# A change to a kernel

A Trainium2 kernel in Tile. Each change is traced through the code before it is run; then its result is given, and at the end why.

## The inputs

From the reference program:

~~~python
D_MODEL = 1024
BATCH = 1
SEQ = 2048
DEPTH = 1
DEC_BATCH = 1
DEC_SEQ = 32
PAST_LEN = 128
CHUNK = 64
HEAD_DIM = 64
N_HEADS_A = 4
N_HEADS_B = 8
WIDTH_A = N_HEADS_A * 2 * HEAD_DIM
WIDTH_B = N_HEADS_B * HEAD_DIM
MIX_WIDTH = WIDTH_A + WIDTH_B
IN_COLS = 3 * WIDTH_A + 3 * WIDTH_B
D_FF = 4 * D_MODEL
D_PLE = 256
N_BUCKETS = 32
MAX_DISTANCE = 128
BAND_CHUNKS = 8
WINDOW_B = BAND_CHUNKS * CHUNK
BAND_LEN = WINDOW_B + CHUNK
REL_CLIP = 128
Q_BLOCK = 128
EPS = 1e-6
SUBLN_EPS = 1e-5
NEG = -1e30
kernel_name = "hymba_diff_band_stream_step"
_drawn_inputs = setup_inputs
def setup_inputs(seed: int = 0) -> dict:
    key = jax.random.key(seed)
    ks = jax.random.split(key, 32)
    f32 = jnp.float32
    nrm = lambda k, shape, s: jax.random.normal(k, shape, f32) * s
    cache_b_len = min(WINDOW_B, PAST_LEN)
    return {
        "x_prompt": nrm(ks[0], (BATCH, SEQ, D_MODEL), 1.0),
        "x_sample": nrm(ks[1], (DEC_BATCH, DEC_SEQ, D_MODEL), 1.0),
        "cache_a_k": nrm(ks[2], (DEPTH, DEC_BATCH, PAST_LEN, N_HEADS_A, 2, HEAD_DIM), 1.0),
        "cache_a_v": nrm(ks[3], (DEPTH, DEC_BATCH, PAST_LEN, N_HEADS_A, 2 * HEAD_DIM), 1.0),
        "cache_b_k": nrm(ks[4], (DEPTH, DEC_BATCH, cache_b_len, N_HEADS_B, HEAD_DIM), 1.0),
        "cache_b_v": nrm(ks[5], (DEPTH, DEC_BATCH, cache_b_len, N_HEADS_B, HEAD_DIM), 1.0),
        "p_prompt": nrm(ks[6], (DEPTH, BATCH, SEQ, D_PLE), 1.0),
        "p_sample": nrm(ks[7], (DEPTH, DEC_BATCH, DEC_SEQ, D_PLE), 1.0),
        "t5_table": nrm(ks[8], (N_BUCKETS, N_HEADS_A), 0.5),
        "g_attn": 1.0 + nrm(ks[9], (DEPTH, D_MODEL), 0.02),
        "w_in": nrm(ks[10], (DEPTH, D_MODEL, IN_COLS), D_MODEL ** -0.5),
        "lambda_q1": nrm(ks[11], (DEPTH, HEAD_DIM), 0.1),
        "lambda_k1": nrm(ks[12], (DEPTH, HEAD_DIM), 0.1),
        "lambda_q2": nrm(ks[13], (DEPTH, HEAD_DIM), 0.1),
        "lambda_k2": nrm(ks[14], (DEPTH, HEAD_DIM), 0.1),
        "subln_g": 1.0 + nrm(ks[15], (DEPTH, 2 * HEAD_DIM), 0.02),
        "band_table": nrm(ks[16], (DEPTH, 2 * REL_CLIP + 1, N_HEADS_B), 0.5),
        "out_norm_b": 1.0 + nrm(ks[17], (DEPTH, WIDTH_B), 0.02),
        "w_out": nrm(ks[18], (DEPTH, MIX_WIDTH, D_MODEL), MIX_WIDTH ** -0.5),
        "g_mlp": 1.0 + nrm(ks[19], (DEPTH, D_MODEL), 0.02),
        "w_up": nrm(ks[20], (DEPTH, D_MODEL, D_FF), D_MODEL ** -0.5),
        "w_down": nrm(ks[21], (DEPTH, D_FF, D_MODEL), D_FF ** -0.5),
        "w_ple_gate": nrm(ks[22], (DEPTH, D_MODEL, D_MODEL), D_MODEL ** -0.5),
        "w_ple_proj": nrm(ks[23], (DEPTH, D_PLE, D_MODEL), D_PLE ** -0.5),
        "g_final": 1.0 + nrm(ks[24], (D_MODEL,), 0.02),
    }
def setup_inputs(seed=0):
    import zlib
    import numpy as np
    out = dict(_drawn_inputs(seed))
    spreads = {}
    factors = {'lambda_k2': 3.428,
     'subln_g': 6.488,
     'out_norm_b': 5.487,
     'g_mlp': 3.777,
     'g_final': 2.847}
    for name, (base, spread) in spreads.items():
        noise = np.random.default_rng([zlib.crc32(name.encode()), seed]).standard_normal(out[name].shape)
        drawn = base * np.exp(spread * noise) if base else spread * noise
        out[name] = __import__('jax').numpy.asarray(drawn.astype(out[name].dtype))
    for name, factor in factors.items():
        out[name] = (out[name] * factor).astype(out[name].dtype)
    return out
~~~

## The kernel

This version passes the check below. Parts that the changes do not touch are left out, as marked.

~~~python
import math
from contextlib import ExitStack
from itertools import chain, islice
import numpy as np
import concourse.bacc as bacc
import concourse.bass as bass
import concourse.tile as tile
from concourse import mybir
from concourse.bass_utils import run_bass_kernel_spmd
from concourse.masks import make_identity
F32 = mybir.dt.float32
F32R = mybir.dt.float32r
# ... lines 13 to 15 left out
PSUM = bass.MemoryType.PSUM
P = 128
D = 1024
SP = 2048
SS = 32
T = SP + SS
PAST = 128
# ... lines 23 to 25 left out
DPLE = 256
# ... lines 27 to 30 left out
BLK = 544
# ... lines 32 to 37 left out
BN = {0: 512, 1: 512, 2: 512, 3: 544}
HALVES = [(0, 1), (2, 3)]
# ... lines 40 to 59 left out
MM = 2
# ... lines 61 to 69 left out
def drain(gen):
    for _ in gen:
        pass
def weave2(main, sides, at):
    n = 0
    for _ in main:
# ... lines 76 to 79 left out
    for side in sides:
        drain(side)
def weave(main, side, step, i=0, n=1):
    for _ in main:
        if i % step == 0:
            for _ in range(n):
                next(side, None)
        i += 1
    drain(side)
class Rings:
    def __init__(self, *rings):
        self.rings, self.i = rings, 0
    def tile(self, *args, **kw):
        pool, kw["tag"] = self.rings[self.i % len(self.rings)]
        self.i += 1
        return pool.tile(*args, **kw)
# ... lines 96 to 98 left out
    def tile(self, *args, bufs=1, **kw):
        return self.pool.tile(*args, bufs=max(bufs - self.cap, 1), **kw)
class Parts:
    def __init__(self, tiles, per):
        self.tiles, self.per = tiles, per
# ... lines 104 to 106 left out
class Sized:
    def __init__(self, pool, aw, whole=False):
        self.pool, self.aw, self.whole = pool, aw, whole
    def tile(self, *args, **kw):
        return self.pool.tile(*args, **kw)
class Kern:
    def __init__(self, tc, a):
# ... lines 114 to 116 left out
        self.nt = 3
        self.pieces = None
    def dma(self, dst, src):
        if dst.dtype == F32R:
            dst = dst.bitcast(F32)
        if src.dtype == F32R:
            src = src.bitcast(F32)
        return self.nc.sync.dma_start(dst, src)
    def pool_tt(self, out, a, b, op):
        nc = self.nc
        if len(out.shape) == 2:
            n = out.shape[1]
            m = -(-n // PW)
            for i in range(m):
                sl = slice(n * i // m, n * (i + 1) // m)
                nc.gpsimd.tensor_tensor(out[:, sl], a[:, sl], b[:, sl], op=op)
            return
        k, n = out.shape[1:]
# ... lines 135 to 139 left out
        for i in range(0, k, s):
            sl = slice(i, min(i + s, k))
            nc.gpsimd.tensor_tensor(out[:, sl], a[:, sl], b[:, sl], op=op)
    def split(self, hi, lo, raw, hi_eng="act", lo_eng="pool"):
        nc = self.nc
        if hi_eng == "act":
            nc.scalar.activation(hi, raw, AF.Copy)
        else:
            nc.vector.tensor_copy(hi, raw)
        if lo_eng == "pool":
            self.pool_tt(lo, raw, hi.bitcast(F32), ALU.subtract)
        else:
# ... lines 152 to 158 stand in the diff
            parts = []
            for x in range(2):
                parts.append(self.piece([n] + shape[1:]))
                self.split(*parts[x], raw[:, n * x : n * x + n], hi_eng, lo_eng)
            return tuple(Parts([p[i] for p in parts], n) for i in range(2))
        if pool is None:
            hi = self.wp.tile([P] + shape, F32R, tag="wh", bufs=3, name="wh")
            lo = self.wp.tile([P] + shape, F32R, tag="wl", bufs=3, name="wl")
        else:
            hi = pool.tile([P] + shape, F32R, tag="wh0", bufs=4, name="wh0")
            lo = pool.tile([P] + shape, F32R, tag="wl0", bufs=4, name="wl0")
        self.split(hi, lo, raw, hi_eng, lo_eng)
        return hi, lo
    def piece(self, shape):
        return [r.tile([P] + shape, F32R, name="piece") for r in self.pieces]
    def mm3(self, ps, terms, start=True, stop=True):
        nc = self.nc
        n = len(terms)
        for i, (lh, ll, rh, rl) in enumerate(terms):
            nc.tensor.matmul(ps, lh, rh, start=start and i == 0, stop=False)
            nc.tensor.matmul(ps, lh, rl, start=False, stop=False)
            nc.tensor.matmul(ps, ll, rh, start=False, stop=stop and i == n - 1)
    def rsqrt(self, pool, src, n, scale, eps, eng, tag="rs", np_=P, bufs=None, out=None, vtag=None):
        nc = self.nc
        v = pool.tile([P, n], F32, tag=vtag or tag + "v", bufs=bufs, name="rsv")[:np_]
        nc.scalar.activation(v, src, AF.Copy, scale=scale, bias=eps)
        y0 = pool.tile([P, n], F32, tag=tag + "y", bufs=bufs, name="rsy")[:np_]
        nc.scalar.activation(y0, v, AF.Ln)
        nc.scalar.activation(y0, y0, AF.Exp, scale=-0.5)
        eng.tensor_tensor(v, v, y0, op=ALU.mult)
        eng.tensor_tensor(v, v, y0, op=ALU.mult)
        eng.tensor_scalar(v, v, -0.5, 1.5, op0=ALU.mult, op1=ALU.add)
        out = y0 if out is None else out
        eng.tensor_tensor(out, y0, v, op=ALU.mult)
        return out
    def xsrc(self, t0, n):
        a = self.a
        if t0 < SP:
            return a["x_prompt"][0, t0 : t0 + n, :]
        return a["x_sample"][0, t0 - SP : t0 - SP + n, :]
    def consts(self, cp):
        nc, a = self.nc, self.a
        self.ident = cp.tile([P, P], F32, name="ident")
        make_identity(nc, self.ident)
        ones = cp.tile([P, P], F32, name="ones")
        nc.gpsimd.memset(ones, 1.0)
        self.ones = cp.tile([P, P], F32R, name="ones_r")
# ... lines 206 to 224 stand in the diff
        lv = wk.tile([P, 4, HD], F32, name="lv")
        for i, n in enumerate(("lambda_q1", "lambda_k1", "lambda_q2", "lambda_k2")):
            self.dma(lv[:, i], a[n].broadcast_to([P, HD]))
        pr = wk.tile([P, 2, HD], F32, name="lpr")
        nc.vector.tensor_tensor(pr[:, 0], lv[:, 0], lv[:, 1], op=ALU.mult)
        nc.vector.tensor_tensor(pr[:, 1], lv[:, 2], lv[:, 3], op=ALU.mult)
        s = wk.tile([P, 2], F32, name="lsum")
        nc.vector.tensor_reduce(s, pr, axis=AX.X, op=ALU.add)
        e = wk.tile([P, 2], F32, name="lexp")
        nc.scalar.activation(e, s, AF.Exp)
        self.nlam = cp.tile([P, 1], F32, name="nlam")
        nc.vector.tensor_tensor(self.nlam, e[:, 1:2], e[:, 0:1], op=ALU.subtract)
        nc.vector.tensor_scalar(self.nlam, self.nlam, -LAM_INIT, None, op0=ALU.add)
    def biases(self, wk, ps):
# ... lines 239 to 247 left out
        pa = ps.tile([P, 512], F32, tag="tp", name="pa")
# ... lines 249 to 251 left out
        nc.vector.tensor_scalar(va, va, va[:, 0:1], None, op0=ALU.subtract)
        vb = wk.tile([8, 768], F32, name="vb_row")
        for c0, n in ((0, 512), (512, 256)):
            pb = ps.tile([P, 512], F32, tag="tp", name="pb")
# ... lines 256 to 258 left out
        self.dba = self.dram([4, P * 384], F32, "dba")
        self.dbb = self.dram([8, P * 768], F32, "dbb")
        ra = self.dram([4, 384], F32, "ra")
        rb = self.dram([8, 768], F32, "rb")
        self.dma(ra, va)
        self.dma(rb, vb)
        for h in range(4):
            self.dma(
                self.dba[h].rearrange("(r c) -> r c", c=384), ra[h : h + 1].broadcast_to([P, 384])
            )
        for h in range(8):
            self.dma(
                self.dbb[h].rearrange("(r c) -> r c", c=768), rb[h : h + 1].broadcast_to([P, 768])
            )
    def dram(self, shape, dt, name):
        return self.dp.tile(shape, dt, name=name)
# ... lines 275 to 277 left out
        src = self.dba[h, 127 : 127 + P * 383].rearrange("(p c) -> p c", c=383)[:, :256]
        self.dma(t[:, 256:512], src)
        nc.gpsimd.memset(t[:, 0:256], 0.0)
        nc.gpsimd.memset(t[0:64, 448:512], NEG)
        return t
    def bias_b(self, pool, h):
        nc = self.nc
        t = pool.tile([P, 640], F32, tag="bb", bufs=2, name="bb")
        src = self.dbb[h, 127 : 127 + P * 767].rearrange("(p c) -> p c", c=767)[:, :640]
        self.dma(t, src)
        nc.gpsimd.memset(t[0:64, 576:640], NEG)
# ... lines 289 to 295 stand in the diff
        self.oT = self.dram([P, 8, T], F32, "oT")
# ... lines 297 to 303 stand in the diff
        self.rb[b] = sg.tile([P, BLK], F32, tag="rbt", bufs=3, name="rbt")
    def prep(self, b, acts, pp, mm, tag, first=None):
        nc = self.nc
        aH, aL = acts[b]
# ... lines 308 to 338 stand in the diff
                nc.tensor.transpose(rp[:, c0 % 512 : c0 % 512 + n], r.broadcast_to([n, P]), self.ident[:n, :n])
            late.append(spread)
            yield
        rp = mm.tile([P, 512], F32, tag=tag, name="rp")
        for f in late[:4]:
            f()
        nc.scalar.activation(self.rb[b][:, :512], rp, AF.Copy)
        if b == 3:
            rp = mm.tile([P, 512], F32, tag=tag, name="rp")
            late[4]()
            nc.scalar.activation(self.rb[b][:, 512 : 512 + SS], rp[:, :SS], AF.Copy)
    def ktok(self, b):
        if b < 3:
            return [(0, 512 * b, 512)]
        return [(0, 512 * b, 512), (512, SP + PAST, SS)]
    def vunits(self, grp, c, **kw):
        col = 1536 * grp + 1024 + 256 * c
        wv = self.a["w_in"][0][:, col : col + 256].rearrange("(k p) c -> p k c", p=P)
        return [self.wunit(wv[:, 4 * i : 4 * i + 4], [4, 256], **kw) for i in range(2)]
    def vtile(self, b, i, grp, c, u, acts, sg, mm):
        nc, a = self.nc, self.a
        dv = 128 if grp == 0 else 64
        vo_p, vo_s = (a["va_p"], a["va_s"]) if grp == 0 else (a["vb_p"], a["vb_s"])
        aH, aL = acts[b]
        c0, n = toks(b)[i]
        t0 = 512 * b + c0
        ps = mm.tile([P, 512], F32, tag="mm", name="vps")
        self.mm3(
            ps[:n, :256],
            [
                (aH[:, k, c0 : c0 + n], aL[:, k, c0 : c0 + n], u[k // 4][0][:, k % 4], u[k // 4][1][:, k % 4])
# ... lines 370 to 372 left out
        raw = sg.tile([P, 256], F32, tag="vraw", bufs=2, name="vraw")
        nc.scalar.activation(raw[:n], ps[:n, :256], AF.Copy, scale=self.rcol[:n, 4 * b + i : 4 * b + i + 1])
        hl = sg.tile([P, 256 // dv, 2, dv], F32R, tag="vhl", bufs=2, name="vhl")
        r3 = raw.rearrange("p (h d) -> p h d", d=dv)
        self.split(hl[:n, :, 0], hl[:n, :, 1], r3[:n], "dve", "dve")
        row = t0 if t0 < SP else t0 + PAST
        self.dma(
            self.vS[grp][row : row + n, 512 * c : 512 * c + 512],
# ... lines 381 to 388 left out
    def proj(self, half, grp, acts, sg, mm, tp, vs=range(2), gs=range(4)):
# ... lines 390 to 400 left out
        for g in gs:
            gi = 4 * grp + g
            for kind in range(2):
                col = base + 512 * kind + P * g
                wh, wl = self.wunit(W[:, col : col + P].rearrange("(k p) c -> p k c", p=P), [8, P])
                for b in half:
                    aH, aL = acts[b]
                    hi = sg.tile([P, BLK], F32R, tag="qh", bufs=2, name="qh")
                    lo = sg.tile([P, BLK], F32R, tag="ql", bufs=2, name="ql")
                    if kind == 1:
                        raw = sg.tile([P, BLK], F32, tag="kr", bufs=2, name="kr")
                    for s0, n in SUBS[b]:
                        ps = mm.tile([P, 512], F32, tag="mm", name="qps")
# ... lines 414 to 429 left out
                        else:
                            r_ = raw[:, s0 : s0 + n]
                            nc.vector.tensor_tensor(r_, ps[:, :n], rb, op=ALU.mult)
                        self.split(h_, l_, r_, "act", "pool")
                    if kind == 0:
                        for i, t in enumerate((hi, lo)):
# ... lines 436 to 439 left out
                            if b == 3:
                                self.dma(
                                    self.qS[gi, :, :, 8, i, :SS].rearrange("m r c -> (m r) c"), t[:, 512 : 512 + SS]
                                )
                        yield
                        continue
                    for i, t in enumerate((hi, lo)):
                        for c0, kc, n in self.ktok(b):
                            self.dma(self.kS[gi, i, :, kc : kc + n], t[:, c0 : c0 + n])
                    yield
                    def knat(b=b, g=g, raw=raw):
                        if grp == 0 or b == 3:
                            tps = tp.tile([P, 4, P], F32, tag="mm", name="ktp")
                            for i in range(4):
                                nc.tensor.transpose(tps[:, i], raw[:, i * P : i * P + P], self.ident)
                            kn = sg.tile([P, 4, P], F32, tag="kn", bufs=2, name="kn")
                            nc.scalar.activation(kn, tps, AF.Copy)
                            t0 = 512 * b if grp == 0 else 0
                            self.dma(
                                ko_p[t0 : t0 + 512, P * g : P * g + P].rearrange("(i p) c -> p i c", p=P), kn
                            )
                        if b == 3:
                            tps = tp.tile([P, 4, P], F32, tag="mm", name="ktp2")
                            nc.tensor.transpose(tps[:SS, 0], raw[:, 512:544], self.ident)
                            kn = sg.tile([P, 4, P], F32, tag="kn", bufs=2, name="kn2")
                            nc.scalar.activation(kn[:SS, 0], tps[:SS, 0], AF.Copy)
                            self.dma(ko_s[:, P * g : P * g + P], kn[:SS, 0])
                    if grp == 0 or b == 3:
                        late.append(knat)
        while late:
            late.pop(0)()
        yield
    def caches(self, sg, tp):
# ... lines 473 to 488 stand in the diff
                for g in range(4):
                    self.dma(
                        self.kS[4 * grp + g, i, :, SP : SP + PAST], t[:, P * g : P * g + P]
                    )
            for c in range(2):
                raw = sg.tile([P, 256], F32, tag="vraw", bufs=2, name="cvr")
                self.dma(raw, cv[:, 256 * c : 256 * c + 256])
                hl = sg.tile([P, nh // 2, 2, dv], F32R, tag="vhl", bufs=2, name="cvhl")
                r3 = raw.rearrange("p (h d) -> p h d", d=dv)
                self.split(hl[:, :, 0], hl[:, :, 1], r3, "dve", "pool")
                self.dma(
                    self.vS[grp][SP : SP + PAST, 512 * c : 512 * c + 512],
                    hl.rearrange("p a b d -> p (a b d)"),
                )
    def load_q(self, q, gi, ms, j, n=1):
        for d in range(2):
            dst = q[64 * d : 64 * d + 64]
            if j is None:
                for i, m in enumerate(ms):
                    self.dma(dst[:, i, :, :SS], self.qS[gi, m, :, 8, :, :SS])
# ... lines 509 to 517 left out
    def attn_a(self, js, pool, ps_s, ps_t, ps_o):
# ... lines 519 to 522 left out
        for g in range(4):
            ba = self.bias_a(pool, g)
            kts = [pool.tile([P, 2, 1024], F32R, tag="ka", bufs=2 if self.small else 3, name="ka") for _ in range(0, nk, 1024)]
            if last:
                ks = pool.tile([P, 2, PAST + SS], F32R, tag="ks", bufs=1, name="ks")
# ... lines 528 to 540 left out
    def attn_a_pair(self, g, j, ka, ba, pool, ps_s, ps_t, ps_o, late):
# ... lines 542 to 614 left out
        for c0 in range(0, len(kts), 4):
# ... lines 616 to 634 left out
            for qi, w in enumerate(ws):
# ... lines 636 to 639 left out
                tp = ps_t.tile([P, 4, P], F32, tag="tp", name="tpp")
# ... lines 641 to 669 left out
        nc.vector.scalar_tensor_tensor(os_, os_, self.g_sub, r, op0=ALU.mult, op1=ALU.mult)
# ... lines 671 to 722 left out
    def attn_b_pair(self, h, j, kt, v, kb, bb, q, t1, pool, ps_s, ps_t, ps_o, step, late):
# ... lines 724 to 732 left out
        for qi, t in enumerate(tiles):
# ... lines 734 to 748 left out
            def first(qi=qi, nr=nr, k0=k0, n=n, b0=b0, nb=nb, w=w, held=held):
                e = pool.tile([P, 640], F32, tag="e", bufs=4, name="eb")[:nr, :n]
                st = pool.tile([P, 5], F32, tag="st", bufs=4, name="stb")[:nr]
# ... lines 752 to 765 left out
                nc.vector.reciprocal(st[:, 2:3], st[:, 1:2])
                nc.scalar.activation(e, e, AF.Copy, scale=st[:, 2:3])
                return ins.ins
            def second(qi=qi, nr=nr, kts=kts, held=held, end=t is tiles[-1]):
# ... lines 770 to 773 left out
                for x0 in range(0, len(kts), 4):
                    ch = kts[x0 : x0 + 4]
                    tp = ps_t.tile([P, 4, P], F32, tag="tp", name="tpb")
                    for x, (i, kn) in enumerate(ch):
                        nc.tensor.transpose(
                            tp[:kn, x, :nr], e[:, P * (x0 + x) : P * (x0 + x) + kn], self.ident[:nr, :nr]
                        )
                    groups = [(0, len(ch), P)] if not samp else [(0, 1, P), (1, 1, SS)]
                    for a0, na, kn in groups:
                        sl = ch[0][0] - kfirst + a0
                        h_, l_ = (p[:kn, sl : sl + na, i, P * qi : P * qi + nr] for i in range(2))
                        s_ = tp[:kn, a0 : a0 + na, :nr]
                        nc.scalar.activation(h_, s_, AF.Copy)
                        nc.vector.tensor_tensor(l_, s_, h_.bitcast(F32), op=ALU.subtract)
# ... lines 788 to 791 left out
    def attn_b_out(self, samp, nq, spans, kfirst, kb, v, p, t1, ps_o):
        nc = self.nc
        o = ps_o.tile([P, 512], F32, tag="o", name="ob").rearrange("p (i c) -> p i c", i=2)
        if samp:
            order = [(0, P, 0, nq), (1, SS, 0, nq)]
        else:
            s0 = [i for i, _ in spans[0]]
            s1 = [i for i, _ in spans[1]]
            both = [i for i in s0 if i in s1]
            order = [(i, P, 0, 256) for i in both]
            order += [(i, P, 0, 128) for i in s0 if i not in s1]
            order += [(i, P, 128, 256) for i in s1 if i not in s0]
        for x, (i, kn, qa, qb) in enumerate(order):
            vt = v[:kn, (SP - kb) // P + i] if samp else v[:kn, i - kb // P]
            nc.tensor.matmul(
                o[:, :, qa:qb], vt, p[:kn, i - kfirst, :, qa:qb], start=x == 0, stop=x == len(order) - 1
            )
# ... lines 809 to 841 stand in the diff
        return t
    def onorm(self, b, wk, ps, tag, dst):
        nc = self.nc
        n, t0 = BN[b], 512 * b
        sq = wk.tile([P, BLK], F32, tag="acc", bufs=2, name="sqacc")[:, :n]
        for k in range(4, 8):
            raw = self.raw_o(wk, k, t0, n)
            if k == 4:
                nc.scalar.activation(sq, raw, AF.Square)
            else:
                nc.scalar.activation(raw, raw, AF.Square)
                self.pool_tt(sq, sq, raw, ALU.add)
        yield from self.colnorm2(sq, b, 1.0 / 512, wk, ps, tag, dst, [])
    def oload(self, b, wk, up, out):
        nc = self.nc
        n, t0 = BN[b], 512 * b
        if up.whole:
            oact = [up.tile([P, 8, up.aw], F32R, tag="act", name="oact") for _ in range(2)]
            oact = [[t[:, k, :n] for k in range(8)] for t in oact]
        else:
            oact = [[up.tile([P, up.aw], F32R, tag="u", name="ou")[:, :n] for k in range(8)] for _ in range(2)]
        out[b] = oact
        for k in range(8):
            if k == 4:
                r = wk.tile([P, BLK], F32, tag="r", bufs=2, name="rb")[:, :n]
                self.dma(r, self.rB[:, t0 : t0 + n])
            raw = self.raw_o(wk, k, t0, n)
            if k >= 4:
                nc.vector.scalar_tensor_tensor(
                    raw, raw, self.g_b[:, k - 4 : k - 3], r, op0=ALU.mult, op1=ALU.mult
                )
            self.split(oact[0][k], oact[1][k], raw, "act", "dve")
            yield
    def outproj(self, b, wk, oact, ps, acc):
        nc, a = self.nc, self.a
        n, t0 = BN[b], 512 * b
        W = a["w_out"][0]
        sq = wk.tile([P, BLK], F32, tag="acc", bufs=2, name="sqacc2")[:, :n]
        acc.append(sq)
        for d in range(8):
            wh, wl = self.wunit(W[:, P * d : P * d + P].rearrange("(k p) c -> p k c", p=P), [8, P])
            h = wk.tile([P, BLK], F32, tag="tmp", bufs=self.nt, name="hd")[:, :n]
            self.dma(h, self.xT[:, d, t0 : t0 + n])
            for s0, sn in SUBS[b]:
                p = ps.tile([P, 512], F32, tag="mm", name="ops")[:, :sn]
# ... lines 887 to 896 left out
            else:
                tmp = wk.tile([P, BLK], F32, tag="tmp", bufs=self.nt, name="tmp")[:, :n]
# ... lines 899 to 902 left out
    def cnorm(self, b, wk, act, out, r=None):
        nc = self.nc
        n, t0 = BN[b], 512 * b
# ... lines 906 to 911 left out
        for k in range(8):
            tmp = wk.tile([P, BLK], F32, tag="tmp", bufs=self.nt, name="tmp")[:, :n]
# ... lines 914 to 919 left out
    def cparts(self, b, wk, cs, out, r):
        nc = self.nc
        n, t0 = BN[b], 512 * b
# ... lines 923 to 926 left out
        for k in range(4):
            c = []
            for i in range(2):
                tmp = wk.tile([P, BLK], F32, tag="tmp", bufs=self.nt, name="tmp")[:, :n]
                kk = k + 4 * i
# ... lines 932 to 937 left out
            raw = {"b11": b11, "b21": b21, "b22": b22, "t3": b22, "t1": b12, "t2": b11, "t4": b21}
            def parts(*which):
# ... lines 940 to 948 left out
    def cstage(self, b, up, out, r):
        nc = self.nc
        n, t0 = BN[b], 512 * b
# ... lines 952 to 954 left out
        def parts(k, *which):
# ... lines 956 to 960 left out
        for k in range(4):
            c = []
            for i in range(2):
                tmp = up.tile([P, up.aw], F32, tag="u", name="ct")[:, :n]
                kk = k + 4 * i
# ... lines 966 to 989 left out
    def colnorm(self, *args):
        out = []
        drain(self.colnorm2(*args, out))
# ... lines 993 to 995 left out
        n, t0, subs = BN[b], 512 * b, SUBS[b]
# ... lines 997 to 1017 left out
    def mlp_up(self, ch, nf, blocks, st, wk, up, mm):
# ... lines 1019 to 1024 left out
        for f, b in order:
# ... lines 1026 to 1033 left out
            for s0, sn in SUBS[b]:
                ps = mm.tile([P, 512], F32, tag="mm", name="ups")[:, :sn]
# ... lines 1036 to 1039 left out
                r = wk.tile([P, BLK], F32, tag="tmp", bufs=self.nt, name="relu")[:, :sn]
# ... lines 1041 to 1044 left out
    def mlp_down(self, ch, nf, blocks, us, st, wk, mm):
# ... lines 1046 to 1048 left out
        for dh in range(nf):
# ... lines 1050 to 1055 left out
            for d in range(nd):
                dd = nd * dh + d
                for b in blocks:
                    h = st[b][0]
                    for s0, sn in SUBS[b]:
                        ps = mm.tile([P, 512], F32, tag="mm", name="dps")[:, :sn]
# ... lines 1062 to 1086 left out
        for _ in c:
# ... lines 1088 to 1091 left out
    def mlp7(self, b, hh, box, ops, wk, up, mm, md):
# ... lines 1093 to 1096 left out
        def downs(ch, us):
            for dh in range(2):
# ... lines 1099 to 1102 left out
                for d in range(4):
                    for s0, sn in SUBS[b]:
                        ps = md.tile([P, 512], F32, tag="mm", name="dps")[:, :sn]
# ... lines 1106 to 1121 left out
        def prod(out, more, w, x):
            ps = banks.tile([P, 512], F32, name="ups")[:, :m]
# ... lines 1124 to 1133 left out
        def tmp(name, w):
            return wk.tile([P, BLK], F32, tag="tmp", bufs=self.nt, name=name)[:, :w]
# ... lines 1136 to 1138 left out
                raws.append(self.rawp.tile([P, 4, 256], F32, bufs=2, name="wr"))
# ... lines 1140 to 1168 left out
        drain(g)
        h = hh.tile([P, 8, BLK], F32, tag="h", name="h")
# ... lines 1171 to 1173 left out
        for ch in range(DFF // (2 * P)):
            if ch > 0:
                w = {}
                drain(weights(ch, w, self.piece))
            us = []
            for f in range(2):
                us.append([up.tile([P, up.aw], F32R, tag="u", name=x)[:, :n] for x in ("uh", "ul")])
            r0, r1 = tmp("r0", n), tmp("r1", n)
            c11, c12, c21, c22 = r0[:, :m], r0[:, m:], r1[:, :m], r1[:, m:]
            t1 = prod(tmp("t1", m), None, w["a11"], "b11")
            prod(c11, t1, w["a12"], "b21")
            u2 = prod(tmp("u2", m), t1, w["s2"], "t2")
            next(prev, None)
            t5 = prod(tmp("t5", m), None, w["s1"], "t1")
            next(prev, None)
            u3 = prod(tmp("u3", m), u2, w["s3"], "t3")
# ... lines 1190 to 1198 left out
            drain(prev)
            prev = downs(ch, us)
            yield
        drain(prev)
    def gfin(self, pool):
        self.gf = pool.tile([P, D], F32, name="gf")
        self.dma(self.gf, self.a["g_final"].unsqueeze(0).broadcast_to([P, D]))
    def hparts(self, b, wk, up, out):
        n, t0 = BN[b], 512 * b
        hH, hL = [[up.tile([P, BLK], F32R, tag="u", name="hu")[:, :n] for k in range(8)] for _ in range(2)]
        out.append((hH, hL))
        for k in range(8):
            raw = wk.tile([P, BLK], F32, tag="tmp", bufs=self.nt, name="hraw")[:, :n]
            self.dma(raw, self.hS[:, k, t0 : t0 + n])
# ... lines 1213 to 1226 stand in the diff
            hc = [act.tile([P, 4, 272], F32R, tag="cs", name="hc").rearrange("p a b -> p (a b)") for _ in range(8)]
            hH, hL = [[hc[4 * i + k // 2][:, BLK * (k % 2) : BLK * (k % 2) + n] for k in range(8)] for i in range(2)]
        elif wk is None:
            hH = act.tile([P, 8, act.aw], F32R, tag="act", name="hH")
            hL = act.tile([P, 8, act.aw], F32R, tag="act", name="hL")
            hH, hL = [[t[:, k, :n] for k in range(8)] for t in (hH, hL)]
        else:
            hH, hL = [[up.tile([P, BLK], F32R, tag="u", name="hu")[:, :n] for k in range(8)] for _ in range(2)]
        if made is None:
            for k in range(8):
                self.split(hH[k], hL[k], h[:, k, :n], "act", "dve" if k % 2 else "pool")
        for dq in range(2):
# ... lines 1239 to 1241 left out
            for d4 in range(4):
                d = 4 * dq + d4
                wh, wl = self.wunit(Wg[:, P * d : P * d + P].rearrange("(k p) c -> p k c", p=P), [8, P])
                for s0, sn in SUBS[b]:
                    pg = md.tile([P, 512], F32, tag="mm", name="gps")[:, :sn]
# ... lines 1247 to 1250 left out
                    sg = (
                        up.tile([P, BLK], F32, tag="u", name="sig") if wk is None
                        else wk.tile([P, BLK], F32, tag="tmp", bufs=self.nt, name="sig")
                    )[:, :sn]
                    nc.scalar.activation(sg, pg, AF.Abs)
                    nc.scalar.activation(sg, sg, AF.Exp, scale=-1.0)
                    nc.scalar.activation(sg, sg, AF.Ln, bias=1.0)
                    end = b == 3 and d >= 6
                    nc.vector.scalar_tensor_tensor(sg, pg, 0.0, sg, op0=ALU.min, op1=ALU.subtract)
                    nc.scalar.activation(sg, sg, AF.Exp)
                    pq = md.tile([P, 512], F32, tag="mm", name="pps")[:, :sn]
                    self.mm3(
                        pq,
                        [
                            (
                                ph[:, k, P * d4 : P * d4 + P],
                                pl[:, k, P * d4 : P * d4 + P],
                                pT[0][k][:, s0 : s0 + sn],
                                pT[1][k][:, s0 : s0 + sn],
# ... lines 1270 to 1280 left out
    def final(self, b, h, up, fk, mm, md=None):
        nc, a = self.nc, self.a
        t0 = 512 * b
        sts, yns = {}, {}
        phased = md is not None
        def side(c0, tn, q):
# ... lines 1287 to 1290 left out
            st = sts[c0]
            yp = (md if phased and q == 1 else mm).tile([P, 512], F32, tag="mm", name="yp")
# ... lines 1293 to 1332 left out
        for c0, tn in toks(b):
            side(c0, tn, 0)
            side(c0, tn, 1)
            st = sts[c0]
# ... lines 1337 to 1339 left out
    def run(self):
        tc, nc, a = self.tc, self.nc, self.a
        with ExitStack() as top:
# ... lines 1343 to 1352 left out
            self.rawp = Rings((self.wp, "wr"))
# ... lines 1354 to 1357 left out
            mm = Rings((mz, "mm"), (mz, "mm"), (opened(mmx, "mmx", 1, PSUM), "mm"))
            tp = mm
            psx = ExitStack()
            ps_s = opened(psx, "pss", 4 - MM, PSUM, "right")
            ps_t = opened(psx, "pst", 2, PSUM, "right")
# ... lines 1363 to 1368 left out
            with ExitStack() as x:
                pp = opened(x, "pp0", 3, side="right")
                wv = opened(x, "wv0", 1, side="right")
                acts = {b: self.actpair() for b in HALVES[0]}
                for b in HALVES[0]:
# ... lines 1374 to 1377 left out
                ring = Rings((ps_s, "s"), (ps_t, "tp"))
                todo = [(b, i) for b in HALVES[0] for i in range(4)]
                gen = (y for b in HALVES[0] for y in self.prep(b, acts, pp, ring, "s", first if b == 0 else None))
# ... lines 1381 to 1383 left out
                units.append(self.vunits(0, 1, pool=wv))
                self.gains(cp)
                for b, i in todo:
                    for c in range(2):
                        self.vtile(b, i, 0, c, units[c], acts, sg, mm)
                    next(gen, None)
            ppx = ExitStack()
            pp = opened(ppx, "pp", 1)
            self.rawp = Rings((self.wp, "wr"), (opened(ppx, "wr3", 1), "wr"))
            with ExitStack() as x:
# ... lines 1394 to 1401 stand in the diff
                pool = opened(x, "a0", 1, side="right")
                for js in JA0:
                    self.attn_a(js, pool, ps_s, ps_t, ps_o)
            drain(self.proj((0,), 1, acts, sg, mm, tp))
            def lifted(gen):
                while True:
                    with tc.high_priority(tc.tile_snap_priority() - mark):
                        done = next(gen, self) is self
                    if done:
                        return
                    yield
            acts[2] = self.actpair()
            self.rows(2, sg)
            weave(self.proj((1,), 1, acts, sg, mm, tp), lifted(self.prep(2, acts, pp, mm, "mm")), 3)
            acts[3] = self.actpair()
# ... lines 1417 to 1419 left out
            for js in JB[: len(JB) // 2]:
                self.attn_b(js, bp, ps_s, ps_t, ps_o)
            weave(self.proj((2,), 1, acts, sg, mm, tp), lifted(self.prep(3, acts, pp, mm, "mm")), 3)
            ppx.close()
            self.rawp = Rings((self.wp, "wr"))
            self.caches(sg, tp)
            drain(self.proj((3,), 1, acts, sg, mm, tp))
            wqx = ExitStack()
            wq = opened(wqx, "wq", 1, side="right")
            for js in JB[len(JB) // 2 :]:
                self.attn_b(js, bp, ps_s, ps_t, ps_o)
            def proj_a():
                yield from self.proj(HALVES[1], 0, acts, sg, mm, tp, gs=range(GS))
                for b in HALVES[1]:
                    yield from self.proj((b,), 0, acts, sg, mm, tp, vs=(), gs=range(GS, 4))
            weave2(proj_a(), [self.onorm(b, wq, mm, "mm", self.rB) for b in HALVES[0]], ONP)
# ... lines 1436 to 1440 left out
            drain(self.oload(0, wq, actq, oa))
# ... lines 1442 to 1453 left out
            acc, cn, st = {}, {}, {}
# ... lines 1455 to 1459 left out
            with ExitStack() as x:
                oq = Sized(opened(x, "oq", 2), 512, True)
                weave(self.outproj(0, wk, oa[0], mm, acc[0]), self.oload(1, wk, oq, oa), 1, 0, OW)
                weave(self.outproj(1, wk, oa[1], mm, acc[1]), norms(0, actq, mm), 1, 1)
            hq = opened(sq_, "hq", 1)
            uq = Sized(opened(sq_, "uq", 8), 512)
            up = Sized(opened(top, "uh", 20, side="right"), BLK)
            oxs = ExitStack()
            ox = opened(oxs, "ox", 1, side="right")
            def hload(pool, w, b):
                h = pool.tile([P, 8, w], F32, tag="h", name="h")
                self.dma(h[:, :, : BN[b]], self.hS[:, :, 512 * b : 512 * b + BN[b]])
                return h
            for b in HALVES[0]:
                if b == 1:
                    drain(self.cnorm(1, wk, actq, cn))
                    drain(self.oload(2, ox, up, oa))
# ... lines 1477 to 1479 left out
                if b == 0:
                    next(m)
                    self.colnorm(acc[1][0], 1, 1.0 / D, wk, mm, "mm", self.rS)
                weave2(m, [self.onorm(i, wk, mm, "mm", self.rB) for i in HALVES[1]] if b == 0 else [], ONQ)
                if b == 0:
                    self.dma(self.hS[:, :, 512 * b : 512 * b + 512], h)
            drain(self.gate(1, h, uq, actq, mm))
# ... lines 1487 to 1489 left out
            md = opened(top, "md", 8 - MM, PSUM, "right")
            drain(self.final(1, h, uq, fk, mm))
            sq_.close()
            wpx.close()
            self.wp = opened(top, "wp4", 6)
            wx = opened(top, "wx", 2, side="right")
            self.sums = wx
            self.pieces = [Rings(*[(self.wp, t)] * 3, (wx, t)) for t in ("wh", "wl")]
            wk = opened(top, "wk4", 1, side="right")
            fk = opened(top, "fk4", 1, side="right")
            self.nt = 8
            self.rawp = Rings((self.wp, "wr"), (wk, "wr"))
            self.gfin(fk)
            cs = Sized(opened(top, "cs", 14, side="right"), None)
# ... lines 1504 to 1509 stand in the diff
                hp = self.hparts(0, wk, up, made)
                for _ in range(3):
                    next(g)
                    next(hp, None)
                r2 = self.colnorm(acc[2][0], 2, 1.0 / D, wk, mm, "mm", None)
                c = self.cparts(2, wk, cs, ops, r2)
# ... lines 1516 to 1522 stand in the diff
            weave(g, self.along(c, m), 1)
            f = self.final(0, h, up, fk, mm)
            for _ in range(2):
                next(m)
            h = box[0]
            r3 = self.colnorm(acc[3][0], 3, 1.0 / D, wk, mm, "mm", None)
            parts = {}
            weave(m, chain(f, self.cstage(3, up, parts, r3)), 1)
            g = self.gate(2, h, up, None, md, wk)
            next(g)
            self.cload(3, cs, ops, parts)
            box = []
            m = self.mlp7(3, hh[0], box, ops[3], wk, up, mm, md)
            weave(g, self.along(iter(range(3)), m), 1)
            f = self.final(2, h, up, fk, mm)
            for _ in range(2):
                next(m)
            h = box[0]
            weave(m, f, 1)
            g = self.gate(3, h, up, cs, md)
            f = self.final(3, h, up, fk, mm, md)
            for _ in range(5):
                next(g)
            for _ in range(3):
                next(g)
                next(f, None)
                next(f, None)
            drain(f)
OUTS = {
    "y_prompt": (1, SP, D),
    "y_sample": (1, SS, D),
    "ka_p": (SP, 512),
    "va_p": (SP, 512),
    "kb_p": (512, 512),
    "vb_p": (512, 512),
    "ka_s": (SS, 512),
    "va_s": (SS, 512),
# ... lines 1560 to 1569 stand in the diff
    for n, v in arrays.items():
        a[n] = nc.dram_tensor(n, v.shape, mybir.dt.from_np(v.dtype), kind="ExternalInput").ap()
    for n, s in OUTS.items():
        a[n] = nc.dram_tensor(n, s, F32, kind="ExternalOutput").ap()
    with tile.TileContext(nc, schedule_with_timeline_sim=True) as tc:
        Kern(tc, a).run()
    r = run_bass_kernel_spmd(nc, [arrays], core_ids=[0]).results[0]
    return (
        r["y_prompt"],
        r["y_sample"],
        r["ka_p"].reshape(1, 1, SP, 4, 2, HD),
        r["va_p"].reshape(1, 1, SP, 4, 2 * HD),
        r["kb_p"].reshape(1, 1, 512, 8, HD),
        r["vb_p"].reshape(1, 1, 512, 8, HD),
        r["ka_s"].reshape(1, 1, SS, 4, 2, HD),
        r["va_s"].reshape(1, 1, SS, 4, 2 * HD),
        r["kb_s"].reshape(1, 1, SS, 8, HD),
        r["vb_s"].reshape(1, 1, SS, 8, HD),
    )
~~~

## The check

Each version is built for the chip and then run in the instruction-level simulator with its race detector on. The run must end, and the outputs must be finite and agree with the reference within bounds. A version can fail by a data race, a semaphore race, a deadlock, NaN or inf, wrong values, a read of memory that it has not written, or a refusal by the build. The simulator fills memory that was never written with NaN and refuses most reads of bytes that still belong to an earlier tile. Tile gives a tile its slot at its first write; tiles of one tag take their slots in the order in which the code first writes them, while other ready work may be reordered; a deadlock over slots is found when the kernel is built.

## Change 1, to the kernel above

~~~diff
--- before.py
+++ after.py
@@ -152,7 +152,10 @@
             nc.vector.tensor_tensor(lo, raw, hi.bitcast(F32), op=ALU.subtract)
     def wunit(self, src, shape, hi_eng="act", lo_eng="pool", pool=None):
         nc = self.nc
-        raw = self.rawp.tile([P] + shape, F32, bufs=2, name="wr")
+        if pool is None:
+            raw = self.rawp.tile([P] + shape, F32, bufs=2, name="wr")
+        else:
+            raw = pool.tile([P] + shape, F32, tag="wr0", bufs=4, name="wr0")
         self.dma(raw, src)
         if self.pieces is not None:
             n = shape[0] // 2
@@ -206,19 +209,19 @@
         nc.vector.tensor_copy(self.ones, ones)
         def cols(name, ap, k):
             t = cp.tile([P, k], F32, name=name)
-            self.dma(t, ap.rearrange("(k p) -> p k", p=P))
+            self.dma(t, ap)
             return t
-        self.g_attn = cols("g_attn_s", a["g_attn"][0], 8)
+        self.g_attn = cols("g_attn_s", a["g_attn"], 8)
         self.rcol = cp.tile([P, 17], F32, name="rcol")
     def gains(self, cp):
         nc, a = self.nc, self.a
         def cols(name, ap, k):
             t = cp.tile([P, k], F32, name=name)
-            self.dma(t, ap.rearrange("(k p) -> p k", p=P))
+            self.dma(t, ap)
             return t
-        self.g_mlp = cols("g_mlp_s", a["g_mlp"][0], 8)
-        self.g_b = cols("g_b_s", a["out_norm_b"][0], 4)
-        self.g_sub = cols("g_sub_s", a["subln_g"][0], 1)
+        self.g_mlp = cols("g_mlp_s", a["g_mlp"], 8)
+        self.g_b = cols("g_b_s", a["out_norm_b"], 4)
+        self.g_sub = cols("g_sub_s", a["subln_g"], 1)
         nc.vector.tensor_scalar(self.g_sub, self.g_sub, 1.0 - LAM_INIT, None, op0=ALU.mult)
     def lam(self, cp, wk):
         nc, a = self.nc, self.a
@@ -289,7 +292,8 @@
         nc.gpsimd.memset(t[64:128, 0:64], NEG)
         return t
     def scratch(self):
-        self.xT = self.dram([P, 8, T], F32, "xT")
+        self.xT = self.a["x_t"]
+        self.pT = self.a["p_t"]
         self.qS = self.dram([8, 2, 64, 9, 2, 256], F32, "qS")
         self.kS = self.dram([8, 2, P, KC], F32, "kS")
         self.vS = [self.dram([KC, D], F32, "vSa"), self.dram([KC, D], F32, "vSb")]
@@ -297,7 +301,6 @@
         self.hS = self.dram([P, 8, T], F32, "hS")
         self.rS = self.dram([P, T], F32, "rS")
         self.rB = self.dram([P, T], F32, "rB")
-        self.pS = self.dram([P, 2, 2, T], F32, "pS")
     def actpair(self):
         return [self.act.tile([P, 8, BLK], F32R, tag="act", name=n) for n in ("aH", "aL")]
     def rows(self, b, sg):
@@ -308,31 +311,22 @@
         late = []
         for i, (c0, n) in enumerate(toks(b)):
             t0 = 512 * b + c0
-            x = pp.tile([P, D], F32, tag="x", name="x")
-            self.dma(x[:n], self.xsrc(t0, n))
+            xt = pp.tile([P, 8, P], F32, tag="xt", name="xt")
+            self.dma(xt[:, :, :n], self.xT[:, :, t0 : t0 + n])
             if first is not None:
                 first()
                 first = None
-            xt = pp.tile([P, 8, P], F32, tag="xt", name="xt")
+            x = pp.tile([P, D], F32, tag="x", name="x")
+            self.dma(x[:n], self.xsrc(t0, n))
+            m = 2 if b == 0 and i == 0 else 1
+            for k in range(0, 8, 8 // m):
+                ks = slice(k, k + 8 // m)
+                xg = xt[:, ks, :n]
+                g = self.g_attn[:, ks].unsqueeze(2).broadcast_to([P, 8 // m, n])
+                nc.vector.tensor_tensor(xg, xg, g, op=ALU.mult)
+                self.split(aH[:, ks, c0 : c0 + n], aL[:, ks, c0 : c0 + n], xg, "act", "dve")
             st = pp.tile([P, 1], F32, tag="st", name="st")
-            nc.scalar.activation(
-                xt[:n].rearrange("p a b -> p (a b)"), x[:n], AF.Square, accum_out=st[:n]
-            )
-            for h in range(2):
-                xp = mm.tile([P, 4, P], F32, tag=tag, name="xp")
-                for k in range(4):
-                    kk = 4 * h + k
-                    nc.tensor.transpose(xp[:, k, :n], x[:n, kk * P : kk * P + P], self.ident[:n, :n])
-                for k in range(4):
-                    kk = 4 * h + k
-                    g = self.g_attn[:, kk : kk + 1]
-                    hi, lo = aH[:, kk, c0 : c0 + n], aL[:, kk, c0 : c0 + n]
-                    nc.scalar.activation(hi, xp[:, k, :n], AF.Copy, scale=g)
-                    nc.vector.scalar_tensor_tensor(
-                        lo, xp[:, k, :n], g, hi.bitcast(F32), op0=ALU.mult, op1=ALU.subtract
-                    )
-                nc.vector.tensor_copy(xt[:, 4 * h : 4 * h + 4, :n], xp[:, :, :n])
-            self.dma(self.xT[:, :, t0 : t0 + n], xt[:, :, :n])
+            nc.scalar.activation(x[:n], x[:n], AF.Square, accum_out=st[:n])
             r = self.rcol[:n, 4 * b + i : 4 * b + i + 1]
             self.rsqrt(pp, st[:n], 1, 1.0 / D, EPS, nc.vector, "r1", n, out=r)
             def spread(r=r, c0=c0, n=n):
@@ -473,16 +467,12 @@
         nc, a = self.nc, self.a
         for grp in range(2):
             nh, dv = (4, 128) if grp == 0 else (8, 64)
-            ck = a["cache_a_k"] if grp == 0 else a["cache_b_k"]
+            ck = a["ck_t"][grp]
             cv = a["cache_a_v"] if grp == 0 else a["cache_b_v"]
-            kn = sg.tile([P, 512], F32, tag="kn", bufs=2, name="ckn")
-            self.dma(kn, ck)
-            tps = tp.tile([P, 4, P], F32, tag="mm", name="ctp")
-            for g in range(4):
-                nc.tensor.transpose(tps[:, g], kn[:, P * g : P * g + P], self.ident)
+            tf = sg.tile([P, BLK], F32, tag="kr", bufs=2, name="ckr")[:, :512]
+            self.dma(tf, ck)
             hi = sg.tile([P, BLK], F32R, tag="qh", bufs=2, name="ckh")[:, :512]
             lo = sg.tile([P, BLK], F32R, tag="ql", bufs=2, name="ckl")[:, :512]
-            tf = tps.rearrange("p a b -> p (a b)")
             nc.scalar.activation(hi, tf, AF.Copy)
             nc.vector.tensor_tensor(lo, tf, hi.bitcast(F32), op=ALU.subtract)
             for i, t in enumerate((hi, lo)):
@@ -809,33 +799,6 @@
         nc.scalar.activation(t1, o[64:128, 0, :nq], AF.Copy)
         nc.vector.tensor_tensor(t1, o[0:64, 0, :nq], t1, op=ALU.add)
         nc.vector.tensor_tensor(t1, o[0:64, 1, :nq], t1, op=ALU.add)
-    def prep_p(self, sg, wk, ps):
-        nc, a = self.nc, self.a
-        for b in range(4):
-            t0 = 512 * b
-            n = BN[b]
-            pn = wk.tile([P, 5, DPLE], F32, tag="pn", bufs=2, name="pn")
-            self.dma(pn[:, :4], a["p_prompt"][0, 0, t0 : t0 + 512].rearrange("(i p) c -> p i c", p=P))
-            if b == 3:
-                self.dma(pn[:SS, 4], a["p_sample"][0, 0])
-            for k in range(2):
-                hi = sg.tile([P, BLK], F32R, tag="qh", bufs=2, name="pph")
-                lo = sg.tile([P, BLK], F32R, tag="ql", bufs=2, name="ppl")
-                pieces = [(0, 512)] + ([(512, SS)] if b == 3 else [])
-                for c0, w in pieces:
-                    tp = ps.tile([P, 512], F32, tag="tp", name="ppt")
-                    for i in range(max(w // P, 1)):
-                        m = min(w, P)
-                        nc.tensor.transpose(
-                            tp[:, P * i : P * i + m], pn[:m, c0 // P + i, P * k : P * k + P], self.ident[:m, :m]
-                        )
-                    nc.scalar.activation(hi[:, c0 : c0 + w], tp[:, :w], AF.Copy)
-                    nc.vector.tensor_tensor(
-                        lo[:, c0 : c0 + w], tp[:, :w], hi[:, c0 : c0 + w].bitcast(F32), op=ALU.subtract
-                    )
-                self.dma(self.pS[:, 0, k, t0 : t0 + n], hi[:, :n])
-                self.dma(self.pS[:, 1, k, t0 : t0 + n], lo[:, :n])
-                yield
     def raw_o(self, wk, k, t0, n):
         t = wk.tile([P, BLK], F32, tag="tmp", bufs=self.nt, name="oraw")[:, :n]
         self.dma(t, self.oT[:, k, t0 : t0 + n])
@@ -1213,14 +1176,23 @@
             self.split(hH[k], hL[k], raw, "act", "dve" if k % 2 else "pool")
             if k in (2, 5):
                 yield
-    def gate(self, b, h, up, act, md, wk=None, made=None):
+    def ptile(self, b, up, wk):
+        n, t0 = BN[b], 512 * b
+        pT = [[up.tile([P, BLK], F32R, tag="u", name="pT") for _ in range(2)] for _ in range(2)]
+        for k in range(2):
+            raw = (
+                up.tile([P, up.aw], F32, tag="u", name="praw") if wk is None
+                else wk.tile([P, BLK], F32, tag="tmp", bufs=self.nt, name="praw")
+            )[:, :n]
+            self.dma(raw, self.pT[:, k, t0 : t0 + n])
+            self.split(pT[0][k][:, :n], pT[1][k][:, :n], raw, "act", "dve")
+        return pT
+    def gate(self, b, h, up, act, md, wk=None, made=None, pT=None):
         nc, a = self.nc, self.a
         n, t0 = BN[b], 512 * b
         Wg, Wp = a["w_ple_gate"][0], a["w_ple_proj"][0]
-        pT = [[up.tile([P, BLK], F32R, tag="u", name="pT") for _ in range(2)] for _ in range(2)]
-        for i in range(2):
-            for k in range(2):
-                self.dma(pT[i][k][:, :n], self.pS[:, i, k, t0 : t0 + n])
+        if pT is None:
+            pT = self.ptile(b, up, wk)
         if made is not None:
             hH, hL = made
         elif wk is None and act.aw is None:
@@ -1394,8 +1366,7 @@
                 wk = opened(x, "setup", 1, side="right")
                 self.lam(cp, wk)
                 self.biases(wk, ps_t)
-                qk = self.proj(HALVES[0], 0, acts, sg, mm, Rings((ps_t, "tp")), vs=())
-                weave(qk, self.prep_p(sg, wk, ps_t), 2)
+                drain(self.proj(HALVES[0], 0, acts, sg, mm, Rings((ps_t, "tp")), vs=()))
             self.small = True
             mark = tc.tile_snap_priority()
             with ExitStack() as x:
@@ -1504,6 +1475,7 @@
             ops = {}
             with ExitStack() as x:
                 act = Sized(opened(x, "acth", 2), BLK, True)
+                pT = self.ptile(0, up, wk)
                 weave(self.outproj(2, wk, oa[2], md, acc[2]), self.oload(3, wk, act, oa), 1, 0, 2)
                 g = self.outproj(3, wk, oa[3], md, acc[3])
                 made = []
@@ -1516,7 +1488,7 @@
                 weave(g, islice(c, 2), 1)
             hh = [opened(top, f"hh{i}", 1) for i in range(2)]
             h = hload(hh[0], BLK, 0)
-            g = self.gate(0, h, up, None, md, wk, made[0])
+            g = self.gate(0, h, up, None, md, wk, made[0], pT)
             next(g)
             box = []
             m = self.mlp7(2, hh[1], box, ops[2], wk, up, mm, md)
@@ -1560,10 +1532,19 @@
     "kb_s": (SS, 512),
     "vb_s": (SS, 512),
 }
+def columns(*parts):
+    t = np.concatenate(parts).T
+    return np.ascontiguousarray(t.reshape(-1, P, T).transpose(1, 0, 2))
 def kernel(**inputs):
     arrays = {k: np.ascontiguousarray(v) for k, v in inputs.items()}
-    for n in ("cache_a_k", "cache_a_v", "cache_b_k", "cache_b_v"):
+    for n in ("cache_a_v", "cache_b_v"):
         arrays[n] = arrays[n].reshape(PAST, 512)
+    ck = [arrays.pop(n).reshape(PAST, 4, P) for n in ("cache_a_k", "cache_b_k")]
+    arrays["ck_t"] = np.ascontiguousarray(np.stack(ck).transpose(0, 3, 2, 1)).reshape(2, P, 512)
+    arrays["x_t"] = columns(arrays["x_prompt"][0], arrays["x_sample"][0])
+    arrays["p_t"] = columns(arrays.pop("p_prompt")[0, 0], arrays.pop("p_sample")[0, 0])
+    for n in ("g_attn", "g_mlp", "out_norm_b", "subln_g"):
+        arrays[n] = np.ascontiguousarray(arrays[n].reshape(-1, P).T)
     arrays["onehot_a"], arrays["onehot_b"] = onehots()
     nc = bacc.Bacc("TRN2", target_bir_lowering=False, num_devices=1, dynamic_dma_scratch_size=1024)
     a = {}
~~~

### Trace

1. The hunks in the diff's order:
- `wunit`: the raw tile comes from `pool` under tag "wr0", bufs=4, when a pool is given.
- `consts` and `gains`: `cols` copies an already transposed input.
- `scratch`: `xT` and `pT` become the inputs `x_t` and `p_t`; `pS` goes.
- `prep`: `xt` is loaded transposed and scaled in place. The PSUM tiles `xp` and the store to `xT` go.
- `caches`: keys load into a "kr" tile from `ck_t`; the PSUM tile `tps` goes.
- `prep_p` is removed. `ptile` is added and used by `gate`, with an optional `pT` argument.
- `run`: the weave becomes a drain, and `ptile(0, up, wk)` is hoisted before `outproj(2)`.
- Host: `columns`, `ck_t`, `x_t`, `p_t` and the transposed gains.

2. `columns(x_prompt[0], x_sample[0])`: parts (2048,1024) and (32,1024) concatenate to (2080,1024). `.T` gives (1024,2080), the reshape gives (8,128,2080), and the transpose gives (128,8,2080). Element [p,k,t] is x[t, 128k+p]. The old store put the transpose of `x[:n, kk*P : kk*P+P]` at `[:, kk, t0:t0+n]`, unscaled, which is the same element. `outproj` reads `self.xT[:, d, t0 : t0 + n]` for the residual. Does the in-place scaling leak into it? It touches only SBUF `xt`, and nothing stores that back.

3. `p_t`: (2048,256) and (32,256) become (128,2,2080), with [p,k,t] = p[t,128k+p]. The removed transposes took columns P*k onward of `pn`, so index k agrees. For b=3, t0=1536 and n=544 cover 1536..2079, and the last 32 are the sample rows.

4. `ck_t`: cache_a_k (1,1,128,4,2,64) reshapes to (128,4,128), and cache_b_k (1,1,128,8,64) to the same. The stack is (2,t,g,f), and transpose(0,3,2,1) gives (2,f,g,t), reshaped to (2,128,512). Column 128g+t of row f is key t, feature f of group g. The old `tps[:, g]` was the transpose of `kn[:, P*g:...]`, the same value. The stores `t[:, P * g : P * g + P]` stay.

5. Gains: (1,1024) reshapes to (8,128), `.T` to (128,8), with [p,k] = g[128k+p], as `"(k p) -> p k"` gave. `out_norm_b` becomes (128,4) and `subln_g` (128,1). These match the tiles of 8, 4 and 1 columns. The popped names `p_prompt`, `p_sample`, `cache_a_k` and `cache_b_k` have no reader left in the printed code.

6. `prep`, first trip b=0, i=0: n=128, m=2. The range gives k=0 and 4, with slices 0:4 and 4:8. A middle trip has m=1, slice 0:8. The last is b=3, i=4: c0=512, n=32, columns 2048..2079, into aH[:, 0:8, 512:544]. `g` is [P,8,1] broadcast to [P,8,n], a step of 0 in the last dimension of an SBUF read. Both inputs start at partition 0, so the Vector engine page's different-quadrant hang does not arise. The write back to `xg` has the same pattern element for element.

7. Is `hi` ready before `lo` reads it? `split(..., "act", "dve")` writes `hi` on ScalarE, and VectorE reads `hi.bitcast(F32)` and `raw`. These are tracked tile accesses, so the waits are generated. The old arithmetic was x*g rounded then minus `hi`; the new one rounds x*g once in fp32 and subtracts, within the same precision. `Square` on `x[:n]` in place sums into `st[:n]`; `x` has no later reader.

8. Slots in `prep`: with pool "pp" of one buffer, each trip writes `xt` and then `x`, one tile per tag, and both die in the trip. No later tile of either tag is needed to finish the earlier one. The removed `xp` tiles only relieve the PSUM ring. `rp` is still allocated before `late` runs, and `spread` keeps its own bound `r`, `c0` and `n`.

9. `wunit` with `pool=wv`: `vunits` gives two units per c, hence four for c=0 and 1, each raw tile 4*256*4 = 4096 bytes. Four slots add 16384 bytes in "wv0". The visible tags then: two activation pairs 69632, weights 32768, staging 29824, "pp0" 24576 and "wv0" 49152, about 206 KB plus constants. SBUF has 229376 bytes per partition, and this build asks for a DMA scratch of only 1024. The full sum cannot be formed with the pool openings left out, but the visible part leaves more than 20 KB for constants.

10. `caches`: "kr" in `sg` has shape [P,BLK], bufs=2, and the new tile takes the same shape. Could a pending `knat` still hold both slots? `while late: late.pop(0)()` empties the list before a `proj` ends, and `caches` runs between two drained projections. All 512 columns of `tf` are written by the DMA before both readers. `hi` and `lo` take it from SBUF, legal on both engines.

11. Removal of `prep_p`: its readers of `pS` were the loads in `gate`, now gone. `weave(qk, ..., 2)` becomes `drain`, so no yield of `proj` is lost. The "pn", "qh" and "ql" uses vanish with their writers and readers together.

12. `ptile`: in `gate`'s matmuls `pT[0][k]` is high and `pT[1][k]` low. `self.split(pT[0][k][:, :n], pT[1][k][:, :n], ...)` fills exactly that, over n columns, which `SUBS[b]` does not exceed. The order of writes is praw, hi, lo for k=0, then again for k=1.

13. Slots of tag "u" for `gate(1, h, uq, actq, mm)`: 8 slots, pT takes 4 and praw at most 2, n=512 fits `up.aw`=512. "sig" tiles come after the praws die. For `gate(3, h, up, cs, md)`, aw=BLK=544 holds n=544, the h parts sit in "cs", and 6 of 20 slots are enough.

14. The hoisted call is the tightest. `oload(2, ox, up, oa)` holds 16 of 20 "u" slots until `outproj(2)` ends. `ptile(0, up, wk)` takes the other 4. Then `hparts(0)` wants 16, while pT stays live to the end of `gate(0)`. Is there a cycle? `outproj(2)` is fully woven before `next(hp)`, and it needs no "u" slot, so the 16 come free. The total is 4+16=20, exactly what `gate(0)` held before. Nothing printed between takes "u": `cparts` receives `cs`, `oload(3)` uses `acth`, and `gate(0)` takes "sig" from `wk`. The `mlp7(2)` "u" tiles wait for the gate's readers, and those readers need none of them.

15. `praw` from `wk` uses "tmp" with `self.nt = 8` already set and "wk4" already opened. Two short-lived tiles fit eight slots. `gate(2)` does the same with 4+16 "u" tiles, praw outside that tag. Its sources are inputs, so no earlier DMA has to be awaited for them.

16. No fault was found. Index maps, widths, writers before readers and slot counts all close. The riskiest new access is the early `pT` in the 20-slot "u" ring beside `oa[2]`, closed by `weave(self.outproj(2, ...))` finishing before `hparts` starts. The remaining doubt is the unprinted SBUF total around "wv0" and the hidden bodies of the MLP stages. The forecast is that the version builds, runs to the end and agrees with the reference.

Verdict before the run: it passes the check (chance of passing: 88 in 100).

### Result

The version passed the check. It also gave the right result on a Trainium2 chip.

## Why change 1 passed

A near version deadlocked:

~~~text
DeadlockException: Deadlock detected!
Tile pT_24319 (needed by I-24327, InstTensorTensor from kernel.py::152) is waiting for a slot of tag 'u' of pool 'uh' (bufs=20); all of that tag's slots are held by hu_23681, hu_23682, hu_23683, hu_23684, hu_23685, hu_23686, hu_23687, hu_23688, hu_23689, hu_23690, hu_23691, hu_23692, hu_23693, hu_23694, hu_23695, hu_23696, pT_24316, pT_24317, pT_24318, praw_24324.
Tile h_24858 (needed by I-24859, InstDMACopy from kernel.py::124) is waiting for a slot of tag 'h' (without tag= or offset=, a tile's tag is its name) of pool 'hh1' (bufs=1); all of that tag's slots are held by lead_24665.
[cut]
~~~

From that version to this one (the hunks that bear on the fault; 2 others are left out):

~~~diff
--- before.py
+++ after.py
@@ -1170,13 +1177,21 @@
             if k in (2, 5):
                 yield
-    def gate(self, b, h, up, act, md, wk=None, made=None):
+    def ptile(self, b, up, wk):
+        n, t0 = BN[b], 512 * b
+        pT = [[up.tile([P, BLK], F32R, tag="u", name="pT") for _ in range(2)] for _ in range(2)]
+        for k in range(2):
+            raw = (
+                up.tile([P, up.aw], F32, tag="u", name="praw") if wk is None
+                else wk.tile([P, BLK], F32, tag="tmp", bufs=self.nt, name="praw")
+            )[:, :n]
+            self.dma(raw, self.pT[:, k, t0 : t0 + n])
+            self.split(pT[0][k][:, :n], pT[1][k][:, :n], raw, "act", "dve")
+        return pT
+    def gate(self, b, h, up, act, md, wk=None, made=None, pT=None):
         nc, a = self.nc, self.a
         n, t0 = BN[b], 512 * b
         Wg, Wp = a["w_ple_gate"][0], a["w_ple_proj"][0]
-        pT = [[up.tile([P, BLK], F32R, tag="u", name="pT") for _ in range(2)] for _ in range(2)]
-        for k in range(2):
-            raw = up.tile([P, BLK if up.aw is None else up.aw], F32, tag="u", name="praw")[:, :n]
-            self.dma(raw, self.pT[:, k, t0 : t0 + n])
-            self.split(pT[0][k][:, :n], pT[1][k][:, :n], raw, "act", "dve")
+        if pT is None:
+            pT = self.ptile(b, up, wk)
         if made is not None:
             hH, hL = made
@@ -1461,4 +1476,5 @@
             with ExitStack() as x:
                 act = Sized(opened(x, "acth", 2), BLK, True)
+                pT = self.ptile(0, up, wk)
                 weave(self.outproj(2, wk, oa[2], md, acc[2]), self.oload(3, wk, act, oa), 1, 0, 2)
                 g = self.outproj(3, wk, oa[3], md, acc[3])
@@ -1473,5 +1489,5 @@
             hh = [opened(top, f"hh{i}", 1) for i in range(2)]
             h = hload(hh[0], BLK, 0)
-            g = self.gate(0, h, up, None, md, wk, made[0])
+            g = self.gate(0, h, up, None, md, wk, made[0], pT)
             next(g)
             box = []
~~~

The tightest place is tag "u" of pool "uh", with 20 slots. For `gate(0, ...)`, `hparts` holds 16 "hu" tiles and `pT` needs 4, so the tag is exactly full and has no slot for a staging tile.

The near version took `praw` from the same tag: `raw = up.tile([P, BLK if up.aw is None else up.aw], F32, tag="u", name="praw")`. Its message lists 16 "hu", 3 "pT" and praw_24324, which makes 20. pT_24319 waits, needed by I-24327, an InstTensorTensor. That is likely the subtraction in `self.split(...)` for k=1, which writes `pT[1][1]` and reads this `praw`. So `praw` cannot be freed before the instruction that waits for the slot, and the peak is 21. The wait of h_24858 is a second line of a cut message; it is likely a consequence.

Here `else wk.tile([P, BLK], F32, tag="tmp", bufs=self.nt, name="praw")` takes the staging tile out of "u" when `wk` is given, and `self.nt = 8`. The early `pT = self.ptile(0, up, wk)` meets the 16 "ou" tiles of `oa[2]`, again 20. Those are released by `outproj(2, ...)`, which runs out before the first `next(hp, None)`.

The slot rule comes from the message and the check's description. Whether the `wk` staging would suffice without the early call is not run.

The trace in hindsight. Steps 14 and 15 decided it: 16 + 4 = 20 in "u", with "praw outside that tag". The recount agrees, and the bytes of step 9 add to 205952.



Step 13's "6 of 20 slots are enough" leaves out that `gate(3, ...)`, having no `wk`, also takes "sig" from "u". Step 16 named the early `pT` as the riskiest access; the near run shows that the staging tile's tag carried the danger.

Steps 9, 14 and 16 leaned on left-out pool openings and on the hidden bodies of `mlp7` and `cparts`. The result settles the space, these slot orders and the values. The chip result was right too.

To carry over. When a change adds a staging tile to a tag whose long-lived tiles already fill every slot, count the peak at the last write that still reads the staging tile. If that write needs a slot of the same tag and every holder is released only after it, take the staging tile from another tag or give the tag one more slot, for example.
